# Encoder layer: seven-product matmuls, windowed attention, gated pooling and output projections

A Trainium2 kernel in Tile, and a series of changes to it. Each change is traced through the code, then its result is given.

`phase1` walks three token blocks of 768, 896 and 896 columns and, for each, 26 weight pairs. Each pair is computed as seven block products `M1` to `M7`, and each of a product's four chunks is a three-matmul split into high and low fp32r parts against operands held in `arena`. Vector and Scalar evacuate PSUM into `z`, `u`, `h` and `s` tiles, and the results are stored to DRAM scratch. `phase2` reads that scratch for windowed attention with a sink and for the projections. Tracked dependencies between tiles order the engines, each tag has a fixed number of slots, and `prog` together with the look-ahead in `run` sets the order in which those slots are asked for.

## The inputs

The reference program's inputs, by name, type and shape:

~~~text
x_prompt: float32 [1, 512, 1024]
x_sample: float32 [1, 2048, 1024]
norm_pre: float32 [1, 1024]
w_in: float32 [1, 1024, 6656]
w_pool_group: float32 [1, 4, 256, 256]
pool_scale: float32 [1, 1024]
w_pool_proj: float32 [1, 1024, 1024]
attn_sink: float32 [1, 16]
w_attn_proj: float32 [1, 1024, 1024]
w_out: float32 [1, 1024, 1024]
norm_post: float32 [1, 1024]
~~~

## The kernel

This version passes the check below. Parts that the changes do not touch are left out, as marked.

~~~python
from contextlib import ExitStack
import numpy as np
import concourse.bass as bass
import concourse.tile as tile
from concourse import mybir
from concourse._compat import with_exitstack
F32 = mybir.dt.float32
F32R = mybir.dt.float32r
BF16 = mybir.dt.bfloat16
AF = mybir.ActivationFunctionType
ALU = mybir.AluOpType
PSUM = bass.MemoryType.PSUM
DRAM = bass.MemoryType.DRAM
D = 1024
SP, SS = 512, 2048
TOK = SP + SS
NKT = 8
TB = 512
HD = 64
NKV = 4
WIN = 128
NEG = -1e30
EPS = 1e-6
POOLW = (2, 4, 8, 16)
NPAIR = 26
BLOCKS = ((0, 768), (768, 1664), (1664, 2560))
HALF = 448
ORDER = ("M1", "M6", "M2", "M5", "M7", "M3", "M4")
WOP = {"M1": "A11", "M2": "A12", "M3": "S4", "M4": "A22", "M5": "S1", "M6": "S2", "M7": "S3"}
XOP = {"M1": "B11", "M2": "B21", "M3": "B22", "M4": "T4", "M5": "T1", "M6": "T2", "M7": "T3"}
SOPS = ("S2", "S1", "S3", "S4")
XS = ("B11", "T2", "B21", "T1", "T3", "B22", "T4")
NX = 7 * 2 * 4 * HALF
TILES = 7
S_AT, T_AT, V_AT, PERIOD = (0, 1, 3, 5), (3, 5, 8), (9, 11, 13), 12
CUTS = (28, 46, 64)
PUTS0, PUTS = (8, 14, 20, 26, 40, 44, 60, 62), (2, 5, 8, 11, 16, 20, 44, 48)
TASKS = ((40, 164), (36, 164), (36, 176))
NW, NZ, NH, NR = 7, 6, 4, 3
@with_exitstack
def encoder(ctx, tc, a, out):
    nc = tc.nc
    V, A, G, T = nc.vector, nc.scalar, nc.gpsimd, nc.tensor
    const = ctx.enter_context(tc.tile_pool(name="const", bufs=1))
    sb = ctx.enter_context(tc.tile_pool(name="sb", bufs=1))
    ps = ctx.enter_context(tc.tile_pool(name="ps", bufs=1, space=PSUM))
    dr = ctx.enter_context(tc.tile_pool(name="dr", bufs=1, space=DRAM))
    PS = {"g": 2, "s": 3, "t": 2, "o": 1}
    def psum(tag):
        return ps.tile([128, 512], F32, tag=tag, bufs=PS[tag], name="ps_" + tag)
    def ztile(dt=F32):
        return sb.tile([128, 1024], dt, tag="z", bufs=NZ, name="z")
    def htile():
        return sb.tile([128, 512], F32, tag="h", bufs=NH, name="h")
    def utile():
        return sb.tile([128, 512], F32, tag="u", bufs=4, name="u")
    def stile():
        return sb.tile([128, 512], F32, tag="s", bufs=2, name="s")
    def rtile():
        return sb.tile([128, 1536], F32, tag="R", bufs=NR, name="R")
    def qtile(dt=F32):
        return sb.tile([128, 2048], dt, tag="Q", bufs=2, name="Q")
    def half_tile():
        return sb.tile([128, 512], F32, tag="A21", bufs=2, name="A21")
    def rope_tile():
        return sb.tile([128, 2, 896], F32, tag="rope", bufs=1, name="rope")
    def row_tile():
        return sb.tile([128, 896], F32, tag="rbc", bufs=1, name="rbc")
    def wtile():
        return sb.tile([128, 2, 512], F32R, tag="w", bufs=NW, name="w")
    def load(shape, src, tag):
        t = const.tile(shape, F32, tag=tag, name=tag)
        nc.sync.dma_start(t, src)
        return t
    def move(dst, src):
        nc.sync.dma_start(dst.bitcast(F32), src.bitcast(F32))
    def store(dst, src):
        G.dma_start(dst.bitcast(F32), src.bitcast(F32))
    def scratch(name, shape, dt=F32):
        return dr.tile(shape, dt, tag=name, bufs=1, name=name)
    def hi_lo(hi, lo, src):
        A.copy(hi, src)
        V.tensor_sub(lo, src, hi.bitcast(F32))
    arena = const.tile([128, NX], F32R, tag="arena", name="arena")
    def region(off, *shape):
        n = int(np.prod(shape))
        x = arena[:, off:off + n]
        if len(shape) == 2:
            x = x.rearrange("p (a b) -> p a b", a=shape[0])
        return x
    mhalf = const.tile([128, 8], F32, tag="mhalf", name="mhalf")
    V.memset(mhalf, -0.5)
    ones = const.tile([128, 1], F32, tag="ones", name="ones")
    V.memset(ones, 1.0)
    rcol = const.tile([128, TOK // 128], F32, tag="rcol", name="rcol")
    xrow = [scratch(f"t{s}_{k}", [128, 4 * (b - a_)]) if s else None for s, (a_, b) in enumerate(BLOCKS) for k in range(4)]
    n0 = BLOCKS[0][1]
    rawu = [scratch(f"rawu{f}", [128, n0 + 24]) for f in range(8)]
    rawg = [scratch(f"rawg{f}", [128, n0]) for f in range(8)]
    ucarry = const.tile([128, 8, 16], F32, tag="ucarry", name="ucarry")
    gcarry = const.tile([128, 8, 8], F32, tag="gcarry", name="gcarry")
    cst = {"mask": const.tile([128, 384], F32, tag="mask", name="mask")}
    wp = [scratch(f"wpool{f}", [128, 1024]) for f in range(8)]
    swd = [scratch(f"sw{p}", [128, 2048]) for p in range(NPAIR)]
    qd = [scratch(f"q{kv}", [128, 4, TOK]) for kv in range(NKV)]
    kd = scratch("k", [128, NKV, TOK])
    vd = scratch("v", [128, NKV, TOK // 128, 128])
    swp = {(n, u, h): scratch(f"{n}{u}_{h}", [128, 2, 512]) for n in ("w_pp", "w_ap") for u in range(8) for h in range(2)}
    swp.update({("w_out", h, u): scratch(f"w_out{h}_{u}", [128, 2, 512]) for h in range(2) for u in range(8)})
    sld = [scratch(f"sl{f}", [128, TOK]) for f in range(8)]
    gad = [scratch(f"ga{f}", [128, TOK]) for f in range(8)]
    gpd = [scratch(f"gp{f}", [128, TOK]) for f in range(8)]
    pbd = [scratch(f"pb{f}", [128, TOK]) for f in range(8)]
    def mm3(o, xs, ys, start, stop, more=False):
        T.matmul(o, lhsT=xs[0], rhs=ys[0], start=start, stop=False, skip_group_check=more)
        T.matmul(o, lhsT=xs[0], rhs=ys[1], start=False, stop=False, skip_group_check=more)
        T.matmul(o, lhsT=xs[1], rhs=ys[0], start=False, stop=stop, skip_group_check=more)
    class Item:
        def __init__(self, make, tiles=1):
            self.make, self.tiles, self.w = make, tiles, None
        def load(self):
            if self.w is None:
                self.w = self.make()
    def run(prog, tiles):
        order = []
        for it, f in prog:
            if it is not None and it not in order[-40:]:
                order.append(it)
        pos = {id(it): i for i, it in enumerate(order)}
        for it, f in prog:
            if it is not None:
                left = tiles
                for x in order[pos[id(it)]:]:
                    left -= x.tiles
                    if left < 0:
                        break
                    x.load()
            f()
    def fold():
        steps = []
        def raw_split(src, n):
            raw = (htile, utile)[n % 2]()
            nc.sync.dma_start(raw, src)
            w = wtile()
            hi_lo(w[:, 0, :], w[:, 1, :], raw)
            return w
        for g in range(4):
            for half in range(2):
                hs = slice(half * 512, (half + 1) * 512)
                it = Item(lambda g=g, half=half, hs=hs: [raw_split(x, 2 * g + half) for x in (a["w_pool_group"][g], a["wu_t"][2 * g, :, hs], a["wu_t"][2 * g + 1, :, hs])], 3)
                st = {}
                for i in range(4):
                    def f(it=it, st=st, i=i, g=g, half=half):
                        if i % 2 == 0:
                            st["p"] = psum("t")
                        o = st["p"][:, i % 2 * 256:(i % 2 + 1) * 256]
                        for c in range(2):
                            u = [it.w[1 + c][:, e, i * 128:(i + 1) * 128] for e in range(2)]
                            mm3(o, u, [it.w[0][:, e, c * 256:(c + 1) * 256] for e in range(2)], c == 0, c == 1)
                        if i % 2 == 1:
                            t = htile()
                            A.copy(t, st["p"])
                            tv = t.rearrange("p (r c) -> p r c", r=2)
                            k0 = half * 4 + i - 1
                            for c in range(2):
                                dst = wp[2 * g + c][:, k0 * 128:(k0 + 2) * 128].rearrange("p (r c) -> p r c", r=2)
                                store(dst, tv[:, :, c * 128:(c + 1) * 128])
                    steps.append((it, f))
        return steps
    ssqs = {}
    def first_stats(k, x):
        t0, t1 = BLOCKS[0][0] // 128, BLOCKS[0][1] // 128
        n = t1 - t0
        if k == 0:
            ssqs["a"] = row_tile()[:, 0:128 * n]
            ssqs["q"] = [qtile() for _ in range(2)]
        o = k // 2 % 2 * 1024
        sq = ssqs["q"][k % 2][:, o:o + 128 * n] if k else ssqs["a"]
        A.activation(sq, x[:, 0:128 * n], AF.Square)
        if k:
            V.tensor_add(ssqs["a"], ssqs["a"], sq)
        if k == 7:
            p = psum("g")
            for t in range(n):
                T.matmul(p[:, t:t + 1], lhsT=ssqs["a"][:, t * 128:(t + 1) * 128], rhs=ones, start=True, stop=True)
            ssqs[0] = sb.tile([128, 16], F32, tag="ssq", bufs=2, name="ssq")
            V.tensor_copy(ssqs[0][:, 0:n], p[:, 0:n])
    def stats_load(s, ts):
        if s not in ssqs:
            ssqs[s] = sb.tile([128, 16], F32, tag="ssq", bufs=2, name="ssq")
        res = []
        for t in ts:
            for j in range(2):
                res.append((t, j, htile()))
                nc.sync.dma_start(res[-1][2], a["x"][t * 128:(t + 1) * 128, j * 512:(j + 1) * 512])
        return res
    def stats_sum(s, xs):
        t0 = BLOCKS[s][0] // 128
        for t, j, x in xs:
            i = 8 * j + t - t0
            A.activation(x, x, AF.Square, accum_out=ssqs[s][:, i:i + 1])
    rbc = {}
    def rstd(s):
        t0, t1 = BLOCKS[s][0] // 128, BLOCKS[s][1] // 128
        n, ssq = t1 - t0, ssqs[s]
        if s > 0:
            G.tensor_add(ssq[:, 0:n], ssq[:, 0:n], ssq[:, 8:8 + n])
        G.tensor_scalar(ssq[:, 0:n], ssq[:, 0:n], 1.0 / D, EPS, op0=ALU.mult, op1=ALU.add)
        G.tensor_tensor(rcol[:, t0:t1], ssq[:, 0:n], mhalf[:, 0:n], ALU.pow)
    def prep_r(s):
        t0, t1 = BLOCKS[s][0] // 128, BLOCKS[s][1] // 128
        rbc[s] = row_tile()
        for c in range(t0, t1, 4):
            n = min(4, t1 - c)
            p = psum("t")
            for i in range(n):
                T.transpose(p[:, i * 128:(i + 1) * 128], rcol[:, c + i:c + i + 1].to_broadcast([128, 128]), cst["ident"])
            A.copy(rbc[s][:, (c - t0) * 128:(c - t0 + n) * 128], p[:, 0:n * 128])
    def normed(s, k, t):
        W = BLOCKS[s][1] - BLOCKS[s][0]
        V.scalar_tensor_tensor(t[:, 0:W], t[:, 0:W], cst["gpre"][:, k:k + 1], rbc[s][:, 0:W], ALU.mult, ALU.mult)
# ... lines 222 to 225 left out
    def xop(r):
        off = XS.index(r) * 8 * HALF
        return [region(off + e * 4 * HALF, 4, HALF) for e in range(2)]
    X = {r: xop(r) for r in XS}
# ... lines 230 to 232 left out
    def first_operands():
        s = 0
        W = BLOCKS[s][1] - BLOCKS[s][0]
        w = W // 2
        l, r = slice(0, w), slice(w, W)
        spare = rtile()
        h = [load_xt(s, k, ztile()) for k in range(4)]
        h += [load_xt(s, 4 + j, spare[:, j * W:(j + 1) * W]) for j in range(2)]
        h += [load_xt(s, k, ztile()) for k in (6, 7)]
        yield
        for k in range(8):
            first_stats(k, h[k])
        yield
        for k in range(4):
            normed(s, k, h[k])
            put("B11", k, h[k][:, l])
        yield
        t1, t2 = [], []
        for k in range(4):
            normed(s, k + 4, h[k + 4])
            t1.append(utile()[:, 0:w])
            t2.append(htile()[:, 0:w])
            V.tensor_sub(t1[k], h[k][:, r], h[k][:, l])
            V.tensor_sub(t2[k], h[k + 4][:, r], t1[k])
            put("T2", k, t2[k])
        yield
        for k in range(4):
            put("B21", k, h[k + 4][:, l])
            V.tensor_sub(h[k + 4][:, l], h[k + 4][:, l], t2[k])
        yield
        for k in range(4):
            put("T1", k, t1[k])
            V.tensor_sub(h[k][:, r], h[k][:, r], h[k + 4][:, r])
        yield
        for k in range(4):
            put("T3", k, h[k][:, r])
        yield
        for k in range(4):
            put("B22", k, h[k + 4][:, r])
        yield
        for k in range(4):
            put("T4", k, h[k + 4][:, l])
        yield
    PIECE = {"B11": 0, "B21": 2, "B22": 3, "T1": 4, "T2": 5, "T3": 6, "T4": 7}
    def later_load(s, k, c):
        a_, b = BLOCKS[s]
        w = (b - a_) // 2
        res = []
        for j in range(2):
            t = htile()[:, 0:w].rearrange("p (i t) -> p i t", i=2)
            nc.sync.dma_start(t, a["xt"][k + 4 * j, :, a_:b].rearrange("p (i t) -> p i t", i=2)[:, :, c * w // 2:(c + 1) * w // 2])
            res.append(t)
        return res
    def later_form(s, k, c, xs):
        x1, x2 = xs
        W = BLOCKS[s][1] - BLOCKS[s][0]
        w = W // 2
        cs = slice(c * w // 2, (c + 1) * w // 2)
        ta, tb = (htile()[:, 0:w].rearrange("p (i t) -> p i t", i=2) for _ in range(2))
        for x, i in ((x1, k), (x2, k + 4)):
            V.scalar_tensor_tensor(x, x, cst["gpre"][:, i:i + 1], rbc[s][:, 0:W].rearrange("p (i t) -> p i t", i=2)[:, :, cs], ALU.mult, ALU.mult)
        V.tensor_sub(ta[:, 0, :], x1[:, 1, :], x1[:, 0, :])
        V.tensor_sub(ta[:, 1, :], x2[:, 1, :], ta[:, 0, :])
        V.tensor_sub(tb[:, 0, :], x1[:, 1, :], x2[:, 1, :])
        V.tensor_sub(tb[:, 1, :], x2[:, 0, :], ta[:, 1, :])
        row = xrow[4 * s + k].rearrange("p (j t) -> p j t", j=8)
        store(row[:, 0, cs], x1[:, 0, :])
        for i, t in enumerate((x2, ta, tb)):
            store(row[:, 2 * i + 2:2 * i + 4, cs], t)
    pieces = {}
    def fetch_operand(s, r):
        w = (BLOCKS[s][1] - BLOCKS[s][0]) // 2
        pieces[r] = []
        for k in range(4):
            t = htile()[:, 0:w]
            nc.sync.dma_start(t, xrow[4 * s + k][:, PIECE[r] * w:(PIECE[r] + 1) * w])
            pieces[r].append(t)
    def put_operand(r):
        for k, t in enumerate(pieces.pop(r)):
            put(r, k, t)
    class Pair:
        def __init__(self, s, n, srcs):
            self.s, self.n, self.srcs = s, n, srcs
            self.R, self.S = None, {}
            self.items = {r: Item(lambda r=r: self.op(WOP[r])) for r in ORDER}
        def raw(self):
            if self.R is not None:
                return
            self.R = rtile()
            for c0, c1, src in self.srcs:
                nc.sync.dma_start(self.R[:, c0:min(c1, 1536)], src[:, 0:min(c1, 1536) - c0])
            if self.s == 0:
                self.A21 = half_tile()
                src = self.srcs[-1][2]
                nc.sync.dma_start(self.A21, src[:, src.shape[-1] - 512:])
        def sums(self):
# ... lines 329 to 331 left out
            S = self.S = {n: q[:, i * 512:(i + 1) * 512] for i, n in enumerate(SOPS)}
# ... lines 333 to 341 left out
        def op(self, n):
# ... lines 343 to 348 left out
            return w
    def pair_steps(pair, post, slot):
        s = pair.s
        w = (BLOCKS[s][1] - BLOCKS[s][0]) // 2
        st, steps = {}, []
        tags = {"A": "g", "B": "s", "C": "o" if slot else "s"}
        def add(u, half, acc, t):
            for dst, c in post.dst(u, half):
                V.tensor_add(dst, acc[:, c], t[:, c])
            post.done(u, half)
        for r in ORDER:
            def f(r=r):
                bank = {"M1": "A", "M2": "A", "M6": "B", "M5": "B", "M3": "B", "M7": "C", "M4": "C"}[r]
                first = r in ("M1", "M6", "M7")
                if first:
                    st[bank] = psum(tags[bank])[:, 0:w]
                acc = st[bank]
                wt = pair.items[r].w
                xh, xl = X[XOP[r]]
                for k in range(4):
                    c = slice(k * 128, (k + 1) * 128)
                    mm3(acc, (wt[:, 0, c], wt[:, 1, c]), (xh[:, k, 0:w], xl[:, k, 0:w]), first and k == 0, k == 3, not first)
                if r == "M1":
                    st["s"] = stile()[:, 0:w]
                    A.copy(st["s"], acc)
                elif r == "M6":
                    st["U2"] = utile()[:, 0:w]
                    V.tensor_add(st["U2"], acc, st["s"])
                elif r == "M2":
                    post.start()
                    for dst, c in post.dst(0, 0):
                        post.first(dst, acc[:, c])
                    post.done(0, 0)
                elif r == "M5":
                    st["U4"] = utile()[:, 0:w]
                    V.tensor_add(st["U4"], acc, st["s"])
                elif r == "M7":
                    add(1, 1, acc, st["U4"])
                elif r == "M3":
                    add(0, 1, acc, st["s"])
                else:
                    add(1, 0, acc, st["U2"])
                    post.finish()
            steps.append((pair.items[r], f))
        return steps
# ... lines 394 to 399 left out
        def start(self):
            self.z = [ztile(), ztile()]
        def dst(self, u, half):
            return [(self.z[u][:, half * self.w:(half + 1) * self.w], slice(0, self.w))]
        def first(self, dst, src):
            A.copy(dst, src)
        def done(self, u, half):
            pass
        def finish(self):
            pass
    class Gate(Post):
        def __init__(self, s, to, fs):
            super().__init__(s)
            self.to, self.fs = to, fs
        def first(self, dst, src):
            A.activation(dst, src, AF.Sigmoid)
# ... lines 416 to 422 left out
    class Silu(Post):
        def __init__(self, s, fs):
            super().__init__(s)
            self.fs = fs
# ... lines 427 to 434 left out
    def load_rope(s, n):
        a_, b = BLOCKS[s]
        t = rope_tile()
        nc.sync.dma_start(t[:, :, 0:b - a_], a[n][:, :, a_:b])
        rope[0] = t
    class Rope(Post):
# ... lines 441 to 443 left out
        def finish(self):
            W = self.W
# ... lines 446 to 453 left out
            V.tensor_add(x2, x2, x1)
            for c, (y, spare) in enumerate(((t1, t2), (x2, x1))):
                hi, lo = spare.bitcast(F32R), y.bitcast(F32R)
                hi_lo(hi, lo, y)
                for e, z in enumerate((hi, lo)):
                    rows = slice((2 * e + c) * 32, (2 * e + c + 1) * 32)
                    for h in range(4):
                        store(self.to[rows, h, self.a:self.b], z[32 * h:32 * h + 32, :])
    class Values(Post):
        def tr_steps(self):
            steps = []
            n = self.W // 128
            for c in range(0, n, 2):
                def f(c=c):
                    m = min(2, n - c)
                    p = psum("t")
                    for i in range(m):
                        for u in range(2):
                            T.transpose(p[:, i * 256 + u * 128:i * 256 + (u + 1) * 128], self.z[u][:, (c + i) * 128:(c + i + 1) * 128], cst["ident"])
                    src = p.rearrange("p (i h d) -> p i h d", i=2, h=4)
                    for i in range(m):
                        vt = htile().bitcast(F32R).rearrange("p (h d) -> p h d", h=4)
                        hi_lo(vt[:, :, 0:64], vt[:, :, 64:128], src[:, i, :, :])
                        store(vd[:, :, self.a // 128 + c + i, :], vt)
                steps.append(f)
            return steps
    class Pool(Post):
        def __init__(self, s, f):
            super().__init__(s)
            self.f = f
            self.last = self.b == TOK
        def start(self):
            super().start()
            u = self.z[0]
            if self.s == 0:
                V.memset(u[:, 0:16], 0.0)
                V.memset(u[:, 16 + SP:24 + SP], 0.0)
            else:
                V.tensor_copy(u[:, 0:16], ucarry[:, self.f, :])
                V.tensor_copy(self.z[1][:, 0:8], gcarry[:, self.f, :])
            self.n = 16 + self.W + (8 if self.s == 0 or self.last else 0)
            if self.last:
                V.memset(u[:, 16 + self.W:24 + self.W], 0.0)
        def dst(self, u, half):
            t0 = half * self.w
            if u == 1:
                return [(self.z[1][:, 8 + t0:8 + t0 + self.w], slice(0, self.w))]
            cuts = [t0, t0 + self.w]
            if self.s == 0 and t0 < SP < t0 + self.w:
                cuts.insert(1, SP)
            return [(self.z[0][:, c + 16 + (8 if self.s == 0 and c >= SP else 0):][:, 0:d - c], slice(c - t0, d - t0)) for c, d in zip(cuts, cuts[1:])]
        def finish(self):
            f, s, W, n = self.f, self.s, self.W, self.n
            u, g = self.z
            V.tensor_copy(ucarry[:, f, :], u[:, 16 + W + (8 if s == 0 else 0) - 16:16 + W + (8 if s == 0 else 0)])
            if s > 0:
                self.silu()
# ... lines 511 to 513 left out
            sg = sb.tile([128, 8], F32, tag="sg", bufs=2, name="sg")
# ... lines 515 to 525 left out
        def pool(self):
            f, s, W, n = self.f, self.s, self.W, self.n
            u, g = self.z
            m = n - 16
            x = pool_mean(f // 2, u, m, self.t, ztile, [(m - 8, 1)] if self.last else [])
            V.tensor_mul(x[:, 0:m], x[:, 0:m], g[:, 0:m])
            store(pbd[f][:, self.a - 8:self.a - 8 + m], x[:, 0:m])
    def pool_mean(k, u, m, tmp, more, edges):
        w = POOLW[k]
        x, c0, st = u, 8 - w // 2, 1
        while st < w:
            c = m + w - 2 * st
            if len(tmp) < 2 and st > 1:
                tmp.append(more())
            d = tmp[0] if x is not tmp[0] else tmp[1]
            V.tensor_add(d[:, 0:c], x[:, c0:c0 + c], x[:, c0 + st:c0 + st + c])
            x, c0, st = d, 0, 2 * st
        for o, e in edges:
            G.tensor_mul(x[:, o:o + 8], x[:, o:o + 8], cst["edge"][:, k, e, :])
            G.tensor_scalar(x[:, o:o + 8], x[:, o:o + 8], float(w), None, op0=ALU.mult)
        V.scalar_tensor_tensor(x[:, 0:m], x[:, 0:m], 1.0 / w, u[:, 8:8 + m], ALU.mult, ALU.subtract)
        return x
    LATE = (
        (0, 400, 0, 392, [(8, 0)], [(8, 0, 392, 0)]),
        (400, 776, 392, 760, [(112, 1), (128, 0)], [(0, 0, 120, 392), (128, 120, 248, 512)]),
    )
    def late_load(f, j):
        m0, m1, g0, g1 = LATE[j][:4]
        u, g = htile(), htile()
        nc.sync.dma_start(u[:, 0:m1 - m0 + 16], rawu[f][:, m0:m1 + 16])
        nc.sync.dma_start(g[:, 0:g1 - g0], rawg[f][:, g0:g1])
        return u, g
    def late_pool(f, j, ug):
        u, g = ug
        m0, m1, g0, g1, edges, parts = LATE[j]
        tmp = [htile()]
        z, sg = g[:, 0:g1 - g0], tmp[0][:, 0:g1 - g0]
        A.activation(sg, z, AF.Sigmoid)
        V.scalar_tensor_tensor(z, z, cst["pscale"][:, f:f + 1], sg, ALU.mult, ALU.mult)
        x = pool_mean(f // 2, u, m1 - m0, tmp, htile, edges)
        for xo, go, c, t in parts:
            V.tensor_mul(x[:, xo:xo + c], x[:, xo:xo + c], g[:, go:go + c])
            store(pbd[f][:, t:t + c], x[:, xo:xo + c])
    def phase1():
        prog = []
        fs = fold()
        fold0 = [fs[4 * k][0] for k in range(4)]
        forming = first_operands()
        xs0 = {}
        n0 = BLOCKS[0][1] // 128
        def first():
            cst["ident"] = load([128, 128], a["ident"], "ident")
            cst["gpre"] = load([128, NKT], a["norm_pre"], "gpre")
            next(forming)
            for k in range(4):
                fold0[k].load()
            pairs[0].raw()
            pairs[1].raw()
            next(forming)
            rstd(0)
        def second():
            prep_r(0)
            next(forming)
        def third():
            next(forming)
        def consts():
            cst["pscale"] = load([128, NKT], a["pool_scale"], "pscale")
            cst["edge"] = load([128, 4, 2, 8], a["edge"], "edge")
        def src(i):
            return [(0, 2048, a["w_h"][i])]
        def psrc(f):
            return [(0, 1024, wp[f]), (1024, 2048, a["w_pg"][f])]
        pairs, posts = [], []
        for s in range(len(BLOCKS)):
            specs = [(0, src(0), Rope(s, kd)), (1, src(1), Values(s))]
            for kv in range(NKV):
# ... lines 602 to 607 left out
                for j in range(2):
                    g[f"u{j}"] = (18 + 2 * kv + j, psrc(2 * kv + j), Pool(s, 2 * kv + j))
                specs += [g[x] for x in (("q", "ag", "u0", "gp", "u1", "ga") if kv < 3 else ("q", "u0", "ag", "u1", "gp", "ga"))]
            pairs += [Pair(s, n, sr) for n, sr, _ in specs]
            posts += [x for _, _, x in specs]
        def fetch_weights(upto):
            for x in pairs[:upto + 1]:
                x.raw()
            for x in pairs[:upto]:
                if x.s > 0:
                    x.sums()
        def form_next():
            next(forming)
        hooks = {}
        def hook(s, i, j, f):
            hooks.setdefault((s, i, j), []).append(f)
        tasks = [[], [], []]
        def task(s, load, form):
            box = {}
            tasks[s].append((lambda: box.update(x=load()), lambda: form(box["x"])))
        for s in range(len(BLOCKS)):
            hook(s, 1, 6, lambda s=s: load_rope(s, "rope_q"))
            for (i, j), f in zip(((2, 2), (2, 4), (3, 0), (3, 3)), posts[NPAIR * s + 1].tr_steps()):
                hook(s, i, j, f)
            if s + 1 == len(BLOCKS):
                continue
            t0, t1 = BLOCKS[s + 1][0] // 128, BLOCKS[s + 1][1] // 128
            for t in range(t0, t1, 2):
                ts = range(t, min(t + 2, t1))
                def stats(x, s=s, last=t + 2 >= t1):
                    stats_sum(s + 1, x)
                    if last:
                        rstd(s + 1)
                task(s, lambda s=s, ts=ts: stats_load(s + 1, ts), stats)
            for k in range(4):
                for c in range(2):
                    def form(x, s=s, k=k, c=c):
                        if k + c == 0:
                            prep_r(s + 1)
                        later_form(s + 1, k, c, x)
                    task(s, lambda s=s, k=k, c=c: later_load(s + 1, k, c), form)
            hook(s, NPAIR - 3, 6, lambda s=s: fetch_operand(s + 1, XOP[ORDER[0]]))
            for j, r in enumerate(ORDER):
                hook(s, NPAIR - 1, j, lambda r=r: put_operand(XOP[r]))
                if j < 6:
                    hook(s, NPAIR - 1, j, lambda s=s, r=ORDER[j + 1]: fetch_operand(s + 1, XOP[r]))
        for f in range(8):
            for j in range(2):
                task(1 if f < 6 else 2, lambda f=f, j=j: late_load(f, j), lambda x, f=f, j=j: late_pool(f, j, x))
        for u in range(0, 48, 2):
            task(2, lambda u=u: [split_load(u + i) for i in range(2)], lambda x: [split_form(*y) for y in x])
        hook(0, 3, 0, lambda: nc.sync.dma_start(cst["mask"], a["mask"]))
        for j in range(5):
            hook(0, 1, j, form_next)
        hook(0, 1, 6, consts)
        prog.append((None, first))
        prog += fs[0:2]
        prog.append((None, second))
        prog += fs[2:16]
        prog.append((None, third))
        for s in range(len(BLOCKS)):
            prog.append((None, lambda s=s: load_rope(s, "rope_k")))
            seq = []
            for i in range(NPAIR):
                edge = i < 2 or i >= NPAIR - 2
                steps = pair_steps(pairs[NPAIR * s + i], posts[NPAIR * s + i], i % 2 if edge else 1)
                for j in range(7):
                    seq.append((2 * j + (i % 2 if i < 2 else 7 * i if not edge else 14 * NPAIR + i % 2), i, j, steps[j]))
            t0, t1 = TASKS[s]
            n = len(tasks[s])
            for k, (begin, form) in enumerate(tasks[s]):
                t = t0 + (t1 - t0) * k / n
                seq.append((t, None, 0, begin))
                seq.append((t + (t1 - t0) / n - 0.01, None, 0, form))
            for _, i, j, x in sorted(seq, key=lambda v: v[0]):
                if i is None:
                    prog.append((None, x))
                    continue
                prog.append(x)
                if j == 0 and i not in (0, NPAIR - 2):
                    last = NPAIR * s + i + (1 if i in (1, NPAIR - 1) else 2)
                    prog.append((None, lambda last=last: fetch_weights(last)))
                prog += [(None, f) for f in hooks.get((s, i, j), [])]
                if s == 0 and j == 2 and i in (3, 5, 7, 9):
                    k = 16 + 2 * (i - 3)
                    prog += fs[k:k + 4]
        return prog
    def split_load(i):
        key = list(swp)[i]
        h = htile()
        n, u, j = key
        nc.sync.dma_start(h, a[n][u, j] if n == "w_out" else a[n][u, :, j * 512:(j + 1) * 512])
        return h, swp[key]
    def split_form(h, dst):
        t = htile()
        hi, lo = t.bitcast(F32R), h.bitcast(F32R)
        hi_lo(hi, lo, h)
        for e, x in enumerate((hi, lo)):
            store(dst[:, e, :], x)
    SETS = [(region(o, 8, 512), region(o + 4096, 8, 512)) for o in (8192, 0)]
    QT = [region(16384 + i * 2048, 4, 512) for i in range(2)]
    KT = [[region(20480 + i * 1536 + e * 768, 768) for e in range(2)] for i in range(2)]
    VT = [region(23552 + i * 768, 6, 128) for i in range(2)]
    def phase2():
        def constants():
            cst["sink"] = load([128, 16], a["attn_sink"].partition_broadcast(128), "sink")
            cst["nsink"] = const.tile([128, 16], F32, tag="nsink", name="nsink")
            V.tensor_scalar(cst["nsink"], cst["sink"], -1.0, None, op0=ALU.mult)
            cst["gpost"] = [half_tile() for _ in range(2)]
            for j in range(2):
# ... lines 718 to 720 left out
        blocks = [("prompt", SP, 0, 0)] + [("sample", SS, t, SP + t) for t in range(0, SS, TB)]
        def weights(key):
            w = wtile()
            move(w, swp[key])
            return w
        def unit(name, u, post, mov, pre):
            st, steps = {}, []
            for half in range(2):
                it = Item(lambda half=half: weights((name, u, half)))
                for i in range(4):
                    def f(it=it, i=i, k=half * 4 + i):
                        if k == 0:
                            st["p"] = psum("g")
                            pre()
                        c = slice(i * 128, (i + 1) * 128)
                        mm3(st["p"], (it.w[:, 0, c], it.w[:, 1, c]), (mov[0][:, k, :], mov[1][:, k, :]), k == 0, k == NKT - 1)
                        if k == NKT - 1:
                            post(st["p"])
                    steps.append((it, f))
            return steps
        def fetch(src, g0):
            t = utile()
            nc.sync.dma_start(t, src[:, g0:g0 + TB])
            return t
        def put_set(n, k, src):
            t = htile()
            nc.sync.dma_start(t, src)
            hi_lo(SETS[n][0][:, k, :], SETS[n][1][:, k, :], t)
        def puts(st, srcs):
            return [lambda k=k: put_set(st, k, srcs(k)) for k in range(NKT)]
        def at(steps, extra, where=None):
            where = where or [len(steps) * i // len(extra) for i in range(len(extra))]
            res = []
            for i, x in enumerate(steps):
                res += [(None, f) for f, j in zip(extra, where) if j == i]
                res.append(x)
            return res
        def pp_puts(n, st):
            return puts(st, lambda k: pbd[k][:, blocks[n][3]:blocks[n][3] + TB])
        def ap_puts(n, st):
            return puts(st, lambda k: abd[n][k])
        def pp(n, st):
            g0 = blocks[n][3]
            steps = []
            for f in range(8):
                x = {}
                def pre(f=f, x=x):
                    x["g"] = fetch(gpd[f], g0)
                def post(p, f=f, x=x):
                    V.tensor_mul(x["g"], x["g"], p)
                    store(m1d[n][f], x["g"])
                steps += unit("w_pp", f, post, SETS[st], pre)
            return steps
        def ap(n, st, mt):
            g0 = blocks[n][3]
            steps = []
            for f in range(8):
                x = {}
                def pre(f=f, x=x):
                    x["g"], x["m"] = fetch(gad[f], g0), fetch(m1d[n][f], 0)
                def post(p, f=f, x=x):
                    V.tensor_mul(x["g"], x["g"], p)
                    V.tensor_add(x["g"], x["g"], x["m"])
                    hi_lo(SETS[mt][0][:, f, :], SETS[mt][1][:, f, :], x["g"])
                steps += unit("w_ap", f, post, SETS[st], pre)
            return steps
        def out_phase(n, mt, tail):
            seq, S, T0, g0 = blocks[n]
            y = out[seq]
            og = {}
            def evac(half, t, acc):
                i = 2 * t + half
                if not og:
                    og["so"] = sb.tile([128, 8], F32, tag="so", bufs=2, name="so")
# ... lines 795 to 797 left out
                elif t == 3:
                    o = row_tile()[:, 0:512]
                else:
                    if t == 0:
                        og["o"] = rope_tile().rearrange("p a b -> p (a b)")
                    o = og["o"][:, t * 512:(t + 1) * 512]
                A.activation(o, acc, AF.Square, accum_out=so[:, i:i + 1])
                V.tensor_mul(o, acc, cst["gpost"][half])
                ss = og.get(("ss", t))
                if half == 0:
                    og[t] = o
                    ss = og["ss", t] = sb.tile([128, 4], F32, tag="ss", bufs=8, name="ss")
# ... lines 810 to 825 left out
            for half in range(2):
# ... lines 827 to 838 left out
                for u, t in order:
                    def f(it=items[u], u=u, t=t, half=half, late=late):
                        if u == 0:
                            accs[t] = psum(("g" if t < 2 else "o" if t < 3 else "s") if half else ("s" if t < 2 else "t"))
                        m = [SETS[mt][e][:, u, t * 128:(t + 1) * 128] for e in range(2)]
                        w = [it.w[e][:, u, :] for e in range(2)] if late else [it.w[:, e, :] for e in range(2)]
                        mm3(accs[t], m, w, u == 0, u == NKT - 1)
                        if u == NKT - 1:
                            evac(half, t, accs[t])
# ... lines 848 to 867 left out
        def attn_group(n, kv, b):
# ... lines 869 to 878 left out
            def scores(h):
                def f():
                    st = kvt[n, kv]
                    mask, sink, nsink = cst["mask"], cst["sink"], cst["nsink"]
                    if h == 0:
                        x["P"] = rtile()
                        for k in ("nm", "l", "e"):
                            x[k] = sb.tile([128, 4], F32, tag=k, bufs=3, name=k)
                    s = psum("s")[:, 0:nk]
                    q = st["q"][:, h, qc]
                    T.matmul(s, lhsT=q, rhs=st["kh"][:, kc], start=True, stop=False)
                    T.matmul(s, lhsT=q, rhs=st["kl"][:, kc], start=False, stop=True)
                    H = 4 * kv + h
                    nm, l, e = x["nm"], x["l"], x["e"]
                    V.tensor_tensor_reduce(s, s, mask[:, kb0 * 128:kb1 * 128], -1.0, nsink[:, H:H + 1], ALU.add, ALU.min, nm[:, h:h + 1])
                    P = x["P"][:, h * 384:(h + 1) * 384]
                    A.activation(P[:, 0:nk], s, AF.Exp, bias=nm[:, h:h + 1], scale=-1.0, accum_out=l[:, h:h + 1])
                    pr.append(P)
                    if h == 3:
                        G.tensor_add(e, nm, sink[:, 4 * kv:4 * kv + 4])
                        A.activation(e, e, AF.Exp)
                        G.tensor_add(l, l, e)
                        V.reciprocal(l, l)
                        for i in range(4):
                            if i < 3:
                                V.tensor_scalar(pr[i][:, 0:nk], pr[i][:, 0:nk], l[:, i:i + 1], None, op0=ALU.mult)
                            else:
                                A.activation(pr[i][:, 0:nk], pr[i][:, 0:nk], AF.Copy, scale=l[:, i:i + 1])
                        if b == 1 and kv < 3:
                            fetch_kv(n, kv + 1)
                        elif b == 1 and n + 1 < len(blocks):
                            fetch_kv(n + 1, 0)
                return f
            def trans(i):
                def f():
                    tp = psum("t")
                    for h in range(4):
                        T.transpose(tp[:, h * 128:(h + 1) * 128], pr[h][:, i * 128:(i + 1) * 128], cst["ident"])
                    if i % 2 == 0:
                        x["pt"] = qtile(F32R).rearrange("p (i e t) -> p i e t", i=2, e=2)
                    pts[i] = x["pt"][:, i % 2]
                    hi_lo(pts[i][:, 0, :], pts[i][:, 1, :], tp)
                return f
            def pv(i):
                def f():
                    st = kvt[n, kv]
                    if i == 0:
                        x["o"] = psum("o")
                    o = x["o"]
                    v = st["v"][:, k0 + i, :]
                    T.matmul(o, lhsT=v, rhs=pts[i][:, 0, :], start=i == 0, stop=False)
                    T.matmul(o, lhsT=v, rhs=pts[i][:, 1, :], start=False, stop=i == kb1 - kb0 - 1)
                    if i < kb1 - kb0 - 1:
                        return
                    if b == 0:
                        st["ot"] = ztile()
                    ov = st["ot"].rearrange("p (j t) -> p j t", j=2)
                    o4 = o.rearrange("p (j s t) -> p j s t", j=2, s=2)
                    A.copy(ov[0:64, :, qc], o4[64:128, :, 0, :])
                    A.copy(ov[64:128, :, qc], o4[0:64, :, 1, :])
                    V.tensor_add(ov[0:64, :, qc], ov[0:64, :, qc], o4[0:64, :, 0, :])
                    V.tensor_add(ov[64:128, :, qc], ov[64:128, :, qc], o4[64:128, :, 1, :])
                    if b == 3:
                        ot, sl = st["ot"], st["sl"]
                        V.tensor_mul(ot, ot, sl)
                        for j in range(2):
                            store(abd[n][2 * kv + j], ot[:, j * TB:(j + 1) * TB])
# ... lines 946 to 948 left out
        def grid(groups):
# ... lines 950 to 960 left out
            return slots
        def mix(steps, slots):
            res, n, done = [], len(slots), 0
            for i, s in enumerate(slots):
# ... lines 965 to 1008 left out
def _units(w):
    n = w.shape[1] // 128
    return np.ascontiguousarray(w.reshape(NKT, 128, n, 128).transpose(2, 1, 0, 3)).reshape(n, 128, 1024)
def _pair(x, y):
    return np.concatenate([x, y[:, 512:], y[:, :512]], axis=1)
def kernel(**inputs):
# ... lines 1015 to 1046 left out
    aps = {k: nc.dram_tensor("in_" + k, v.shape, mybir.dt.from_np(v.dtype), kind="ExternalInput").ap() for k, v in arrays.items()}
    outs = {
        "prompt": nc.dram_tensor("out_prompt", (SP, D), F32, kind="ExternalOutput").ap(),
        "sample": nc.dram_tensor("out_sample", (SS, D), F32, kind="ExternalOutput").ap(),
# ... lines 1051 to 1056 left out
~~~

## The check

Each version is built for the chip and then run in the instruction-level simulator with its race detector on. The run must end, and the outputs must be finite and agree with the reference within bounds. A version can fail by a data race (a PSUM bank conflict among them), a semaphore race, a deadlock, NaN or inf, wrong values, a read of memory that it has not written, or a refusal by the build. The simulator fills memory that was never written with NaN and refuses most reads of bytes that still belong to an earlier tile. Tile gives a tile its slot at its first write; tiles of one tag take their slots in the order in which the code first writes them, while other ready work may be reordered; a deadlock over slots is found when the kernel is built.

## Change 1, to the kernel above

~~~diff
--- before.py
+++ after.py
@@ -172,19 +172,17 @@
         t0, t1 = BLOCKS[0][0] // 128, BLOCKS[0][1] // 128
         n = t1 - t0
         if k == 0:
-            ssqs["a"] = row_tile()[:, 0:128 * n]
-            ssqs["q"] = [qtile() for _ in range(2)]
-        o = k // 2 % 2 * 1024
-        sq = ssqs["q"][k % 2][:, o:o + 128 * n] if k else ssqs["a"]
+            ssqs["p"] = psum("g")
+        if k % 2 == 0:
+            ssqs["q"] = qtile() if k < 4 else rope_tile().rearrange("p a b -> p (a b)") if k < 6 else row_tile()
+        o = k % 2 * 128 * n if k < 6 else 0
+        sq = ssqs["q"][:, o:o + 128 * n]
         A.activation(sq, x[:, 0:128 * n], AF.Square)
-        if k:
-            V.tensor_add(ssqs["a"], ssqs["a"], sq)
+        for t in range(n):
+            T.matmul(ssqs["p"][:, t:t + 1], lhsT=sq[:, t * 128:(t + 1) * 128], rhs=ones, start=k == 0 and t == 0, stop=k == 7, skip_group_check=True)
         if k == 7:
-            p = psum("g")
-            for t in range(n):
-                T.matmul(p[:, t:t + 1], lhsT=ssqs["a"][:, t * 128:(t + 1) * 128], rhs=ones, start=True, stop=True)
             ssqs[0] = sb.tile([128, 16], F32, tag="ssq", bufs=2, name="ssq")
-            V.tensor_copy(ssqs[0][:, 0:n], p[:, 0:n])
+            V.tensor_copy(ssqs[0][:, 0:n], ssqs["p"][:, 0:n])
     def stats_load(s, ts):
         if s not in ssqs:
             ssqs[s] = sb.tile([128, 16], F32, tag="ssq", bufs=2, name="ssq")
~~~

The change makes `first_stats` sum the squares in one `psum("g")` tile with matmuls against `ones`, and moves the squares into two `qtile` tiles, a `rope_tile` and a `row_tile`. Two things are to be checked: whether every column of `ssqs["p"]` accumulates all eight chunks with `start` set only at `k == 0 and t == 0`, and whether each square in `ssqs["q"]` stays intact until its matmuls have read it.

A `psum("g")` tile is `[128, 512]` fp32: 2 KiB per partition, one whole bank. Each matmul takes 128 columns of `sq` against `ones` and writes one column on all 128 partitions. The Trainium skill's page "PSUM — Partial Sum Buffer" states that a start clears the written-bits of the whole bank in every quadrant it touches, and that a matmul without start overwrites where the bit is clear and adds where it is set. The single start comes first on the tensor engine, since accesses to one bank of a tile are kept in the order of the code. Columns 1 to 5 then overwrite at `k == 0`, and the seven later chunks add to all six columns. `V.tensor_copy` follows the `k == 7` matmuls.

With `n` = 6 a square is 768 wide. Chunks 0 and 1, then 2 and 3, take columns 0 to 1536 of two `qtile` tiles of 2048, which are the two `Q` slots. Chunks 4 and 5 take 1536 of the rope tile's 1792 columns.

Chunks 6 and 7 share columns 0 to 768 of one `row_tile`. The write of chunk 7 overlaps what chunk 6's matmuls read, so tracking holds that `A.activation` until all six have read.

Verdict: it passes the check.

Result: the version passed the check.

## Change 2, to the kernel above

~~~diff
--- before.py
+++ after.py
@@ -577,12 +577,12 @@
             cst["ident"] = load([128, 128], a["ident"], "ident")
             cst["gpre"] = load([128, NKT], a["norm_pre"], "gpre")
             next(forming)
-            for k in range(4):
-                fold0[k].load()
+            fold0[0].load()
+            next(forming)
+            rstd(0)
+            fold0[1].load()
             pairs[0].raw()
             pairs[1].raw()
-            next(forming)
-            rstd(0)
         def second():
             prep_r(0)
             next(forming)
~~~

In `first()`, the change loads only `fold0[0]` before the second `next(forming)` and `rstd(0)`, then loads `fold0[1]` and the first two pairs' raw weights. Two things are to be checked: whether `fold0[2]` and `fold0[3]` are loaded by `run` before their steps read `it.w`, and whether the new order of first writes to tags `h`, `u` and `w` lets every tile get a slot.

`first()` now calls `load` on items 0 and 1 only. The steps of items 2 and 3 are `fs[8:12]` and `fs[12:16]`. Before each step with an item, `run` walks `order[pos[id(it)]:]`, whose first entry is that step's own item, and calls `x.load()` ahead of `f()`. Items 4 to 7 never stood in `fold0` and have no other loader, so the budget covers three tiles. `Item.load` acts only while `self.w is None`. `it.w` is therefore set before items 2 and 3 are read.

`order` follows `prog`, so `w` is still written in item order 0, 1, 2, 3, and `u` by item 1, item 3, then `t1`. Items 0 and 1 fill six of the seven `w` slots. Item 2's last two tiles wait for item 0's four steps.

Only `h` changes order: item 2's raws fall among the fold outputs `t`. Item 0's two `t` tiles are coded ahead of those raws, so item 0's four steps do not wait on them. Once those steps have freed `w` slots, `hi_lo` reads the raws and releases their `h` slots to later `t` tiles. No wait closes on itself.

Verdict: it passes the check.

Result: the version passed the check.

## Change 3, to the kernel above

~~~diff
--- before.py
+++ after.py
@@ -35,7 +35,6 @@
 S_AT, T_AT, V_AT, PERIOD = (0, 1, 3, 5), (3, 5, 8), (9, 11, 13), 12
 CUTS = (28, 46, 64)
 PUTS0, PUTS = (8, 14, 20, 26, 40, 44, 60, 62), (2, 5, 8, 11, 16, 20, 44, 48)
-TASKS = ((40, 164), (36, 164), (36, 176))
 NW, NZ, NH, NR = 7, 6, 4, 3
 @with_exitstack
 def encoder(ctx, tc, a, out):
@@ -621,10 +620,10 @@
         hooks = {}
         def hook(s, i, j, f):
             hooks.setdefault((s, i, j), []).append(f)
-        tasks = [[], [], []]
-        def task(s, load, form):
+        def beside(s, i, load, form, j=0):
             box = {}
-            tasks[s].append((lambda: box.update(x=load()), lambda: form(box["x"])))
+            hook(s, i, j, lambda: box.update(x=load()))
+            hook(s, i, j + 3, lambda: form(box["x"]))
         for s in range(len(BLOCKS)):
             hook(s, 1, 6, lambda s=s: load_rope(s, "rope_q"))
             for (i, j), f in zip(((2, 2), (2, 4), (3, 0), (3, 3)), posts[NPAIR * s + 1].tr_steps()):
@@ -632,30 +631,23 @@
             if s + 1 == len(BLOCKS):
                 continue
             t0, t1 = BLOCKS[s + 1][0] // 128, BLOCKS[s + 1][1] // 128
-            for t in range(t0, t1, 2):
+            for i, t in zip((4, 5, 6, 7), range(t0, t1, 2)):
                 ts = range(t, min(t + 2, t1))
-                def stats(x, s=s, last=t + 2 >= t1):
-                    stats_sum(s + 1, x)
-                    if last:
-                        rstd(s + 1)
-                task(s, lambda s=s, ts=ts: stats_load(s + 1, ts), stats)
-            for k in range(4):
-                for c in range(2):
-                    def form(x, s=s, k=k, c=c):
-                        if k + c == 0:
-                            prep_r(s + 1)
-                        later_form(s + 1, k, c, x)
-                    task(s, lambda s=s, k=k, c=c: later_load(s + 1, k, c), form)
+                beside(s, i, lambda s=s, ts=ts: stats_load(s + 1, ts), lambda x, s=s: stats_sum(s + 1, x))
+            hook(s, 7, 5, lambda s=s: rstd(s + 1))
+            hook(s, 8, 2, lambda s=s: prep_r(s + 1))
+            for i, (k, c) in zip((9, 10, 11, 12, 14, 15, 16, 17), [(k, c) for k in range(4) for c in range(2)]):
+                beside(s, i, lambda s=s, k=k, c=c: later_load(s + 1, k, c), lambda x, s=s, k=k, c=c: later_form(s + 1, k, c, x))
             hook(s, NPAIR - 3, 6, lambda s=s: fetch_operand(s + 1, XOP[ORDER[0]]))
             for j, r in enumerate(ORDER):
                 hook(s, NPAIR - 1, j, lambda r=r: put_operand(XOP[r]))
                 if j < 6:
                     hook(s, NPAIR - 1, j, lambda s=s, r=ORDER[j + 1]: fetch_operand(s + 1, XOP[r]))
-        for f in range(8):
+        for f, (s, i) in enumerate(((1, 13), (1, 18), (1, 19), (1, 20), (1, 21), (1, 22), (2, 4), (2, 5))):
             for j in range(2):
-                task(1 if f < 6 else 2, lambda f=f, j=j: late_load(f, j), lambda x, f=f, j=j: late_pool(f, j, x))
-        for u in range(0, 48, 2):
-            task(2, lambda u=u: [split_load(u + i) for i in range(2)], lambda x: [split_form(*y) for y in x])
+                beside(s, i, lambda f=f, j=j: late_load(f, j), lambda x, f=f, j=j: late_pool(f, j, x), 3 * j)
+        for u in range(48):
+            beside(2, 6 + u % 18, lambda u=u: split_load(u), lambda x: split_form(*x), u // 18)
         hook(0, 3, 0, lambda: nc.sync.dma_start(cst["mask"], a["mask"]))
         for j in range(5):
             hook(0, 1, j, form_next)
@@ -673,16 +665,7 @@
                 steps = pair_steps(pairs[NPAIR * s + i], posts[NPAIR * s + i], i % 2 if edge else 1)
                 for j in range(7):
                     seq.append((2 * j + (i % 2 if i < 2 else 7 * i if not edge else 14 * NPAIR + i % 2), i, j, steps[j]))
-            t0, t1 = TASKS[s]
-            n = len(tasks[s])
-            for k, (begin, form) in enumerate(tasks[s]):
-                t = t0 + (t1 - t0) * k / n
-                seq.append((t, None, 0, begin))
-                seq.append((t + (t1 - t0) / n - 0.01, None, 0, form))
             for _, i, j, x in sorted(seq, key=lambda v: v[0]):
-                if i is None:
-                    prog.append((None, x))
-                    continue
                 prog.append(x)
                 if j == 0 and i not in (0, NPAIR - 2):
                     last = NPAIR * s + i + (1 if i in (1, NPAIR - 1) else 2)
~~~

The change drops `TASKS` and the timed task list, and attaches each load and its form to fixed pair steps through `beside`, keeping the interleaved order of pairs. Two things are to be checked: whether the tag `h` tiles live between each load and its form leave a slot for those the form allocates, and whether `rstd(s + 1)` and `prep_r(s + 1)` follow every `stats_sum` they depend on.

Tag `h` has `NH` = 4 slots. Inner pair `i` places step `j` at key `7 * i + 2 * j`, so pair 14 starts at 98 while pair 13 still has steps 4 to 6 to come. In block 1, pair 13 runs `late_load(0, 0)` at 91, `late_pool` and then `late_load(0, 1)` at 97, and the second `late_pool` at 103. Pair 14 runs `later_load` at 98 and `later_form` at 104.

After 98 all four slots are held: `u` and `g` of the second `late_load`, and the two tiles of `later_load`. At 103 `tmp = [htile()]` needs a fifth for `A.activation(sg, z, AF.Sigmoid)`. `u` and `g` are released only by the rest of that `late_pool`. The other two are released only after `later_form` has read them into `ta` and `tb`, two further `h` tiles that stand behind `tmp` in the tag's order. Nobody can release a slot, so the circle is closed.

The second place is in order: `stats_sum` falls at 34, 41, 48 and 55, `rstd` at 59, `prep_r` at 60.

Verdict: it deadlocks.

Result: the version deadlocked.

~~~text
DeadlockException: Deadlock detected!
Tile h_7036 (needed by I-7037, InstActivation from kernel.py::562) is waiting for a slot of tag 'h' (without tag= or offset=, a tile's tag is its name) of pool 'sb' (bufs=4); all of that tag's slots are held by h_6915, h_6916, h_6942, h_6944.
Tile rope_9250 (needed by I-9251, InstDMACopy from kernel.py::437) is waiting for a slot of tag 'rope' (without tag= or offset=, a tile's tag is its name) of pool 'sb' (bufs=1); all of that tag's slots are held by rope_8974.
Tile Q_9137 (needed by I-9138, InstDMACopy from kernel.py::333) is waiting for a slot of tag 'Q' (without tag= or offset=, a tile's tag is its name) of pool 'sb' (bufs=2); all of that tag's slots are held by Q_8874, Q_8893.
[cut]
~~~

## Change 4, on top of change 1

~~~diff
--- before.py
+++ after.py
@@ -35,7 +35,6 @@
 S_AT, T_AT, V_AT, PERIOD = (0, 1, 3, 5), (3, 5, 8), (9, 11, 13), 12
 CUTS = (28, 46, 64)
 PUTS0, PUTS = (8, 14, 20, 26, 40, 44, 60, 62), (2, 5, 8, 11, 16, 20, 44, 48)
-TASKS = ((40, 164), (36, 164), (36, 176))
 NW, NZ, NH, NR = 7, 6, 4, 3
 @with_exitstack
 def encoder(ctx, tc, a, out):
@@ -567,7 +566,7 @@
     def phase1():
         prog = []
         fs = fold()
-        fold0 = [fs[4 * k][0] for k in range(4)]
+        fold0 = fs[0][0], fs[4][0]
         forming = first_operands()
         xs0 = {}
         n0 = BLOCKS[0][1] // 128
@@ -575,12 +574,12 @@
             cst["ident"] = load([128, 128], a["ident"], "ident")
             cst["gpre"] = load([128, NKT], a["norm_pre"], "gpre")
             next(forming)
-            for k in range(4):
-                fold0[k].load()
+            fold0[0].load()
+            next(forming)
+            rstd(0)
+            fold0[1].load()
             pairs[0].raw()
             pairs[1].raw()
-            next(forming)
-            rstd(0)
         def second():
             prep_r(0)
             next(forming)
@@ -619,10 +618,10 @@
         hooks = {}
         def hook(s, i, j, f):
             hooks.setdefault((s, i, j), []).append(f)
-        tasks = [[], [], []]
-        def task(s, load, form):
+        def beside(s, i, load, form, j=0):
             box = {}
-            tasks[s].append((lambda: box.update(x=load()), lambda: form(box["x"])))
+            hook(s, i, j, lambda: box.update(x=load()))
+            hook(s, i, j + 3, lambda: form(box["x"]))
         for s in range(len(BLOCKS)):
             hook(s, 1, 6, lambda s=s: load_rope(s, "rope_q"))
             for (i, j), f in zip(((2, 2), (2, 4), (3, 0), (3, 3)), posts[NPAIR * s + 1].tr_steps()):
@@ -630,65 +629,51 @@
             if s + 1 == len(BLOCKS):
                 continue
             t0, t1 = BLOCKS[s + 1][0] // 128, BLOCKS[s + 1][1] // 128
-            for t in range(t0, t1, 2):
+            for i, t in zip((4, 5, 6, 7), range(t0, t1, 2)):
                 ts = range(t, min(t + 2, t1))
-                def stats(x, s=s, last=t + 2 >= t1):
-                    stats_sum(s + 1, x)
-                    if last:
-                        rstd(s + 1)
-                task(s, lambda s=s, ts=ts: stats_load(s + 1, ts), stats)
-            for k in range(4):
-                for c in range(2):
-                    def form(x, s=s, k=k, c=c):
-                        if k + c == 0:
-                            prep_r(s + 1)
-                        later_form(s + 1, k, c, x)
-                    task(s, lambda s=s, k=k, c=c: later_load(s + 1, k, c), form)
+                beside(s, i, lambda s=s, ts=ts: stats_load(s + 1, ts), lambda x, s=s: stats_sum(s + 1, x))
+            hook(s, 7, 5, lambda s=s: rstd(s + 1))
+            hook(s, 8, 2, lambda s=s: prep_r(s + 1))
+            for i, (k, c) in zip((9, 10, 11, 12, 14, 15, 16, 17), [(k, c) for k in range(4) for c in range(2)]):
+                beside(s, i, lambda s=s, k=k, c=c: later_load(s + 1, k, c), lambda x, s=s, k=k, c=c: later_form(s + 1, k, c, x))
             hook(s, NPAIR - 3, 6, lambda s=s: fetch_operand(s + 1, XOP[ORDER[0]]))
             for j, r in enumerate(ORDER):
                 hook(s, NPAIR - 1, j, lambda r=r: put_operand(XOP[r]))
                 if j < 6:
                     hook(s, NPAIR - 1, j, lambda s=s, r=ORDER[j + 1]: fetch_operand(s + 1, XOP[r]))
-        for f in range(8):
+        for f, (s, i) in enumerate(((1, 13), (1, 18), (1, 19), (1, 20), (1, 21), (1, 22), (2, 4), (2, 5))):
             for j in range(2):
-                task(1 if f < 6 else 2, lambda f=f, j=j: late_load(f, j), lambda x, f=f, j=j: late_pool(f, j, x))
-        for u in range(0, 48, 2):
-            task(2, lambda u=u: [split_load(u + i) for i in range(2)], lambda x: [split_form(*y) for y in x])
+                beside(s, i, lambda f=f, j=j: late_load(f, j), lambda x, f=f, j=j: late_pool(f, j, x), 3 * j)
+        for u in range(48):
+            beside(2, 6 + u % 18, lambda u=u: split_load(u), lambda x: split_form(*x), u // 18)
         hook(0, 3, 0, lambda: nc.sync.dma_start(cst["mask"], a["mask"]))
         for j in range(5):
             hook(0, 1, j, form_next)
         hook(0, 1, 6, consts)
         prog.append((None, first))
-        prog += fs[0:2]
+        prog += fs[0:4]
         prog.append((None, second))
-        prog += fs[2:16]
+        prog += fs[4:8]
         prog.append((None, third))
+        prog += fs[8:12]
+        fs = fs[12:]
+        duos = [[0, 1]] + [[i] for i in range(2, NPAIR - 2)] + [[NPAIR - 2, NPAIR - 1]]
         for s in range(len(BLOCKS)):
             prog.append((None, lambda s=s: load_rope(s, "rope_k")))
-            seq = []
-            for i in range(NPAIR):
-                edge = i < 2 or i >= NPAIR - 2
-                steps = pair_steps(pairs[NPAIR * s + i], posts[NPAIR * s + i], i % 2 if edge else 1)
+            for duo in duos:
+                at = [NPAIR * s + i for i in duo]
+                steps = [pair_steps(pairs[i], posts[i], j) for j, i in enumerate(at)]
+                last = at[-1] + (1 if len(at) == 2 else 2)
                 for j in range(7):
-                    seq.append((2 * j + (i % 2 if i < 2 else 7 * i if not edge else 14 * NPAIR + i % 2), i, j, steps[j]))
-            t0, t1 = TASKS[s]
-            n = len(tasks[s])
-            for k, (begin, form) in enumerate(tasks[s]):
-                t = t0 + (t1 - t0) * k / n
-                seq.append((t, None, 0, begin))
-                seq.append((t + (t1 - t0) / n - 0.01, None, 0, form))
-            for _, i, j, x in sorted(seq, key=lambda v: v[0]):
-                if i is None:
-                    prog.append((None, x))
-                    continue
-                prog.append(x)
-                if j == 0 and i not in (0, NPAIR - 2):
-                    last = NPAIR * s + i + (1 if i in (1, NPAIR - 1) else 2)
-                    prog.append((None, lambda last=last: fetch_weights(last)))
-                prog += [(None, f) for f in hooks.get((s, i, j), [])]
-                if s == 0 and j == 2 and i in (3, 5, 7, 9):
-                    k = 16 + 2 * (i - 3)
-                    prog += fs[k:k + 4]
+                    for x in steps:
+                        prog.append(x[j])
+                    if j == 0:
+                        prog.append((None, lambda last=last: fetch_weights(last)))
+                    for i in duo:
+                        prog += [(None, f) for f in hooks.get((s, i, j), [])]
+                    if j > 0:
+                        prog += fs[:4]
+                        fs = fs[4:]
         return prog
     def split_load(i):
         key = list(swp)[i]
~~~

The change replaces timed tasks with `beside` hooks, runs inner pairs one after another through `duos`, and places all fold steps ahead of the pairs and in the first duo. Two things are to be checked: whether fold steps store every `wp` slice before a pair's `raw` reads it, and whether tag `h` tiles held by `late_load`, `later_load` and `split_load` leave slots for their forms in the new pair order.

`fold` yields 32 steps. Twelve stand before the pairs; the other 20 follow steps `j` = 1 to 5 of duo `[0, 1]` in block 0, four at a time, so every `store(dst, ...)` into `wp` is coded there. In `specs` the first pair with `psrc` is `u0` of the first `kv`, pair 4. At that duo's `j == 0`, `last` is 2, so `fetch_weights` reaches pairs 0 to 2. Pair 4's `raw` comes with `last` = 4 at duo `[2]`. `wp` is a tracked DRAM tile, so this load waits for the stores coded ahead of it.

A duo of one pair emits all seven steps and hooks before the next pair starts. `late_load` holds two `h` tiles, and `late_pool` adds `tmp[0]` and at most one `more()`: four at most. Its second half loads at step 3, after the first form. `later_load` holds two, plus `ta` and `tb`: four. `split_load` holds up to three, loaded at steps 0, 1 and 2, and each form from step 3 adds one `t`: four.

In block 1, pairs 9 to 12 and 14 to 17 are apart from 13 and 18 to 22. In block 2, 4 and 5 are apart from 6 to 23. Four slots suffice. The fold tiles coded behind `t1` and `t2` wait for the hooks at steps 0 and 1, which ask for no `u` or `h` tile.

Verdict: it passes the check.

Result: the version passed the check.

## Change 5, on top of change 4

~~~diff
--- before.py
+++ after.py
@@ -138,7 +138,7 @@
     def fold():
         steps = []
         def raw_split(src, n):
-            raw = (htile, utile)[n % 2]()
+            raw = utile() if n < 3 else htile()
             nc.sync.dma_start(raw, src)
             w = wtile()
             hi_lo(w[:, 0, :], w[:, 1, :], raw)
@@ -566,7 +566,7 @@
     def phase1():
         prog = []
         fs = fold()
-        fold0 = fs[0][0], fs[4][0]
+        fold0 = [fs[4 * k][0] for k in range(4)]
         forming = first_operands()
         xs0 = {}
         n0 = BLOCKS[0][1] // 128
~~~

The change takes fold raws from `utile` for the first three items and from `htile` for the rest, and lengthens `fold0` to four items. Two things are to be checked: whether the `htile` raws of later items can get slots beside `t2` and the fold outputs `t`, and whether the `utile` raws of the first three items are released so that `t1` can take its four slots.

Items 3 to 7 have their steps after `j` = 1 to 5 of duo `[0, 1]`, and each now brings three `h` raws. `t2` fills all four `h` slots in `third`. Its last reader is `V.tensor_sub(h[k + 4][:, l], h[k + 4][:, l], t2[k])`, in the hook at step 0, which asks for no `h` tile, so these slots open. A raw is then released by its own `hi_lo` once a `w` slot opens, and that slot comes from matmuls of earlier steps. With `TILES` = 7, `run` loads items 3 to 7 each after the previous item's steps, so the `t` tiles of those steps stand ahead of the raws in the tag's order and do not wait on them.

`first()` still loads only `fold0[0]` and `fold0[1]`, so the longer list loads nothing more. Their six `u` raws go into six of the seven `w` slots without waiting. Item 2's raws come through `run`; their `w` slots need only item 0's steps, coded before `third`, which hold no `u` tile.

`t1` thus gets its four slots. Its own readers, the `t2` subtraction and `put("T1", k, t1[k])`, take no further `u` tile, so these are released in turn.

Verdict: it passes the check.

Result: the version passed the check.

## Change 6, to the kernel above

~~~diff
--- before.py
+++ after.py
@@ -673,16 +673,7 @@
                 steps = pair_steps(pairs[NPAIR * s + i], posts[NPAIR * s + i], i % 2 if edge else 1)
                 for j in range(7):
                     seq.append((2 * j + (i % 2 if i < 2 else 7 * i if not edge else 14 * NPAIR + i % 2), i, j, steps[j]))
-            t0, t1 = TASKS[s]
-            n = len(tasks[s])
-            for k, (begin, form) in enumerate(tasks[s]):
-                t = t0 + (t1 - t0) * k / n
-                seq.append((t, None, 0, begin))
-                seq.append((t + (t1 - t0) / n - 0.01, None, 0, form))
             for _, i, j, x in sorted(seq, key=lambda v: v[0]):
-                if i is None:
-                    prog.append((None, x))
-                    continue
                 prog.append(x)
                 if j == 0 and i not in (0, NPAIR - 2):
                     last = NPAIR * s + i + (1 if i in (1, NPAIR - 1) else 2)
~~~

The change removes from `phase1` the code that places the entries of `tasks` in `seq` and appends them to `prog`, leaving the `task` calls in place. Two things are to be checked: whether `swp` and the part of `pbd` produced by `late_pool` are written before `phase2` reads them, and whether `xrow` is written for each later block before `fetch_operand` reads it.

`task` only appends two closures to `tasks[s]`. The removed lines were the ones that carried them into `seq` and `prog`, so no load or form among them is ever called. `split_form` is the writer of `swp`, which `weights` moves into `w` tiles in `phase2`, and `late_pool` writes its part of `pbd`, read by `pp_puts`. Neither is written. Both reads belong to `phase2`, though, and come after all of `phase1`.

`xrow` is stored only in `later_form`, also one of the dropped closures. `fetch_operand` is not a task: it stays in `hooks` at `(0, NPAIR - 3, 6)`. There `fetch_operand(1, "B11")` uses `w` = 448 and `PIECE` 0, and copies columns 0 to 448 of `xrow[4]`, the scratch `t1_0`, into an `h` tile. Not one element of that slice has been stored.

The simulator fills unwritten memory with NaN, so the whole slice is NaN. This read stands in block 0, ahead of both `phase2` reads, and is met first. Whatever bytes stood there instead, block 1 would multiply by them just as wrongly.

Verdict: it produces NaN or inf.

Result: the version produced NaN or inf.

~~~text
NonfiniteError: t1_0_72 has 57344 nan elements, 100%
~~~
